# A change to a kernel

A Trainium2 kernel in Tile. Each change is traced through the code before it is run; then its result is given, and at the end why.

## The inputs

From the reference program:

~~~python
D_MODEL = 2048
BATCH = 1
SEQ = 512
DEPTH = 1
CTX_LEN = 256
GRID_W = 64
HEAD_DIM = 128
ATT_W = (3 * D_MODEL) // 4
N_Q_HEADS = ATT_W // HEAD_DIM
N_KV_HEADS = 4
Q_PER_KV = N_Q_HEADS // N_KV_HEADS
KV_W = N_KV_HEADS * HEAD_DIM
FNET_W = D_MODEL // 4
N_FNET_GROUPS = 4
FNET_GROUP = FNET_W // N_FNET_GROUPS
ROPE_THETA = 10000.0
ROPE_AXIS_DIM = HEAD_DIM // 2
ROPE_NFREQ = ROPE_AXIS_DIM // 2
Q_BLOCK = 128
EPS = 1e-6
OFF_Q = 0
OFF_K = OFF_Q + ATT_W
OFF_V = OFF_K + KV_W
OFF_ZA = OFF_V + KV_W
OFF_UB = OFF_ZA + ATT_W
OFF_ZB = OFF_UB + FNET_W
OFF_GA = OFF_ZB + FNET_W
OFF_GB = OFF_GA + D_MODEL
IN_W = OFF_GB + D_MODEL
R_ZA = 0
R_UB = OFF_UB - OFF_ZA
R_ZB = OFF_ZB - OFF_ZA
R_GA = OFF_GA - OFF_ZA
R_GB = OFF_GB - OFF_ZA
kernel_name = "hybrid_gqa_fnet_gated_dit_block"
_drawn_inputs = setup_inputs
def setup_inputs(seed: int = 0) -> dict:
    key = jax.random.key(seed)
    ks = jax.random.split(key, 16)
    f32 = jnp.float32
    nrm = lambda k, shape, s: jax.random.normal(k, shape, f32) * s
    return {
        "x": nrm(ks[0], (BATCH, SEQ, D_MODEL), 1.0),
        "c": nrm(ks[1], (BATCH, D_MODEL), 1.0),
        "ctx": nrm(ks[2], (BATCH, CTX_LEN, D_MODEL), 1.0),
        "c_ctx": nrm(ks[3], (D_MODEL,), 1.0),
        "w_ada": nrm(ks[4], (DEPTH, D_MODEL, 3 * D_MODEL), D_MODEL ** -0.5),
        "b_ada": nrm(ks[5], (DEPTH, 3 * D_MODEL), 0.01),
        "norm_g": 1.0 + nrm(ks[6], (DEPTH, D_MODEL), 0.01),
        "w_in": nrm(ks[7], (DEPTH, D_MODEL, IN_W), D_MODEL ** -0.5),
        "q_norm_g": 1.0 + nrm(ks[8], (DEPTH, HEAD_DIM), 0.01),
        "k_norm_g": 1.0 + nrm(ks[9], (DEPTH, HEAD_DIM), 0.01),
        "w_proj_a": nrm(ks[10], (DEPTH, ATT_W, D_MODEL), ATT_W ** -0.5),
        "w_proj_b": nrm(ks[11], (DEPTH, FNET_W, D_MODEL), FNET_W ** -0.5),
        "w_out": nrm(ks[12], (DEPTH, D_MODEL, D_MODEL), D_MODEL ** -0.5),
        "final_g": 1.0 + nrm(ks[13], (D_MODEL,), 0.01),
    }
def setup_inputs(seed=0):
    import zlib
    import numpy as np
    out = dict(_drawn_inputs(seed))
    spreads = {}
    factors = {'ctx': 5.043,
     'b_ada': 8.0,
     'norm_g': 8.0,
     'q_norm_g': 8.0,
     'k_norm_g': 8.0,
     'final_g': 5.567}
    for name, (base, spread) in spreads.items():
        noise = np.random.default_rng([zlib.crc32(name.encode()), seed]).standard_normal(out[name].shape)
        drawn = base * np.exp(spread * noise) if base else spread * noise
        out[name] = __import__('jax').numpy.asarray(drawn.astype(out[name].dtype))
    for name, factor in factors.items():
        out[name] = (out[name] * factor).astype(out[name].dtype)
    return out
~~~

## The kernel

This version passes the check below. Parts that the changes do not touch are left out, as marked.

~~~python
from contextlib import ExitStack
import numpy as np
import concourse.bass as bass
import concourse.tile as tile
from concourse import mybir
from concourse._compat import with_exitstack
from concourse.masks import make_identity
F32 = mybir.dt.float32
F32R = mybir.dt.float32r
ACT = mybir.ActivationFunctionType
ALU = mybir.AluOpType
AX = mybir.AxisListType
PSUM = bass.MemoryType.PSUM
DRAM = bass.MemoryType.DRAM
P = 128
D = 2048
T = 512
C = 256
KK = D // P
HD = 128
NH = 12
# ... lines 22 to 30 left out
NS = len(START)
GROUPS = [(0, 1), (1, 1), (2, 2), (4, 4), (8, 4), (12, 4)]
RAW = 4
HL, MORE_HL = 3, 2
FORMS = ("Z5", "S2", "S3", "S4")
# ... lines 36 to 42 left out
NQZ, NGATE = 3, 4
CHUNKS = (0, 2, 1, 3)
LOADED = {"P1": ("Z5",), "P2": ("S2", "S3")}
BRANCH_A, BRANCH_B = (0, 1, 2, 3, 4, 5), (6, 7)
# ... lines 47 to 50 left out
def start_pieces():
    off, r = 0, []
    for kb, nk in GROUPS:
        per = 8 // nk
        new = [(kb, nk, t, min(per, NS - t)) for t in range(0, NS, per)]
        if kb == 0:
            new = [(0, 1, 0, 2), (0, 1, 2, 6)]
# ... lines 58 to 64 left out
def block_kernel(ctx, tc, xT, ctxT, x, c_row, w_ss, w_gate, vecs, qkg, rope, dft_c, dft_s,
# ... lines 66 to 68 left out
    def region(name, side="left", **kw):
        st = ExitStack()
        return st, st.enter_context(tc.tile_pool(name=name, bufs=1, side=side, **kw))
    const = sb("const")
    hm = sb("hm", KK)
    wp = sb("wp")
    bst, bpool = region("bpool", "right")
    rc = bpool.tile([P, C], F32, name="rc")
    dsc = ctx.enter_context(tc.tile_pool(name="dsc", bufs=1, space=DRAM))
    gs = dsc.tile([KK, P], F32, name="gs")
# ... lines 79 to 82 left out
    f_d = dsc.tile([4, P, 8, 256], F32, name="f_d")
# ... lines 84 to 86 left out
    def uid(s):
        cnt[0] += 1
        return f"{s}{cnt[0]}"
    turns = {}
    def slot(pool, shape, dt=F32):
        n = turns[pool] = turns.get(pool, -1) + 1
        return pool.tile([P] + list(shape), dt, tag=f"s{n % KK}", bufs=1, name=uid("s"))
# ... lines 94 to 96 left out
        return ps.tile(list(shape), F32, tag="b1", bufs=4, name=uid("pb"))
# ... lines 98 to 101 left out
        return nc.vector.tensor_tensor(lo, src, hi.bitcast(F32), op=ALU.subtract)
    todo, ahead = [], []
    chain, left = [], [0] * 4
    raw_pools, hl_pools = [(wp, RAW, "raw", RAW)], [wp] * HL
    class Piece:
        def __init__(self, key, parts, cols, n, kind="wp", stage=None, pc=0, nxt=None, dst=None, off=False):
# ... lines 108 to 112 left out
    def start_load():
# ... lines 114 to 120 left out
        free = [p for p in raw_pools for _ in range(p[1] - used.count(p))]
# ... lines 122 to 124 left out
        for p, src in zip(free, e.parts):
            raw = p[0].tile([P, 1024], F32, tag=p[2], bufs=p[3], name=uid("wr"))[:, : e.cols]
# ... lines 127 to 133 left out
    def load_more():
        while todo and len(ahead) < 8 and start_load():
            pass
# ... lines 137 to 149 left out
    def split_piece(e):
        if e.out is not None or e.kind == "raw":
            return
        raws = [r for _, r in e.raws]
# ... lines 154 to 158 left out
        hi, lo = e.dst() if e.dst else hl_tiles()
# ... lines 160 to 162 left out
        else:
            hi, lo = hi[:, : e.cols], lo[:, : e.cols]
# ... lines 165 to 171 left out
    def get(key):
        load_more()
        turn = [e for e in ahead if not e.aside]
        assert turn[0].key == key, (turn[0].key, key)
        for e in turn[: len(hl_pools)]:
            split_piece(e)
        load_more()
        e = turn[0]
        ahead.remove(e)
        free.extend(p[0::2] for p, _ in e.raws if p in retired)
        return e.raws[0][1] if e.kind == "raw" else e.out
# ... lines 183 to 188 left out
    free, retired, home = [], [], {}
    def slot_tile(p, shape, dt):
        return p[0].tile([P] + list(shape), dt, tag=p[1], bufs=1, name=uid("s"))
    def take(shape, dt=F32, pool=None):
        p = next((p for p in free if p[0] is pool), free[0])
        free.remove(p)
        t = slot_tile(p, shape, dt)
        home[id(t)] = p, t
        return t
    def give(*ts):
        free.extend(home.pop(id(t))[0] for t in ts)
    def mm3(o, ah, al, bh, bl, start, stop, cont=False):
        nc.tensor.matmul(o, ah, bh, start=start, stop=False, skip_group_check=cont)
        nc.tensor.matmul(o, ah, bl, start=False, stop=False, skip_group_check=cont)
        nc.tensor.matmul(o, al, bh, start=False, stop=stop, skip_group_check=cont)
# ... lines 204 to 211 left out
    small = const.tile([P, 6 * KK], F32, name="small")
    nc.sync.dma_start(small, vecs)
    cvt, bada, ng = small[:, : 2 * KK], small[:, 2 * KK : 5 * KK], small[:, 5 * KK :]
    bsc1 = const.tile([P, KK], F32, name="bsc1")
    nc.vector.tensor_scalar(bsc1, bada[:, KK : 2 * KK], 1.0, None, op0=ALU.add)
    shift = const.tile([P, KK, 2], F32, name="shift")
    gain = const.tile([P, KK, 2], F32, name="gain")
    gcol = const.tile([P, KK], F32, name="gcol")
    gparts = const.tile([P, 2 * KK], F32, name="gparts")
    pairs = []
    hhi = [None] * KK
    hlo = [None] * KK
    for p in start_pieces():
        stream(("start", p), w_start[p[0] : p[0] + P * p[1]].rearrange("(p c) -> p c", p=P), p[1], p[2 + 1])
    for q in range(2):
        stream(("dfts", q), dft_s[:, q], 1024, 2, "raw")
    stream(("dftc", 0), dft_c, 256, 1, "raw")
    for w, half in ((0, 0), (0, 1), (1, 1)):
        for pc in range(8):
            stream(("kv", w, half, pc), w_kv[w, pc], 1024, 2)
    s_tiles = []
    whole = {}
    def load_form(f, h, q=None):
        if (f, h) not in whole:
            return False
        i = FORM_ROWS.index(f)
        (q or nc.sync).dma_start(whole[f, h], f_d[i, :, 4 * h : 4 * h + 4, :])
# ... lines 239 to 245 stand in the diff
        what = next(p[2] for p in PRODUCTS if p[0] == name)
        for pc in range(4):
            key = (name, g, pc)
            part = lambda i: w[CHAIN[i][0], CHAIN[i][1], pc]
            if isinstance(what, tuple):
                off = name == "P7"
                stream(key, [w[a, b, pc] for a, b in what], 1024, 2, pc=pc, nxt=part(3) if off else None, off=off)
            else:
                stream(key, [part(what)] if what in by_dve else [], 1024, 2, stage=what, pc=pc,
                       nxt=part(what + 1) if what < 2 and what + 1 not in by_dve else None)
                todo[-1].first = part(0)
    flat = lambda v: v.rearrange("p t c -> p (t c)")
    def stream_keys(g):
        stream(("K", g), k_d[g], NKEY, 1, dst=lambda: tiles(g))
        stream(("V", g), flat(v_d[g]), NKEY, KT, dst=lambda: tiles(g))
    DONE = {"P2": (0, 0), "P7": (1, 1), "Q3": (0, 1), "Q4": (1, 0)}
    for g in range(NQZ + NGATE):
        for name in ONE_GROUP:
            if (g, name) == (NQZ + NGATE - 1, "Q4"):
# ... lines 265 to 268 left out
    for i in range(2):
        stream(("b", i), flat(b_d[i]), 1024, 2, dst=lambda: tiles("b"))
    for n, j in enumerate(CHUNKS):
        for pc in BRANCH_B:
            stream(("pab", j, pc), w_pab[j, pc], 1024, 2)
        if n + 1 < NKV:
            stream_keys(n + 1)
    S = {}
    for n, j in enumerate(CHUNKS):
        for pc in BRANCH_A:
            stream(("pab", j, pc), w_pab[j, pc], 1024, 2)
    for name in OUT_GROUP:
        stream_product(name, 8, w_o[1], BY_DVE_OUT)
        if name in DONE:
            half, c = DONE[name]
            stream(("x", half, 2 + c), flat(x[half, 2 + c]), 1024, 1, "raw")
    for name in ONE_GROUP:
        stream_product(name, 9, w_o[0], BY_DVE_OUT)
        half, c = {"P2": (0, 0), "P7": (1, 1), "Q3": (1, 0)}.get(name, (0, 0))
# ... lines 288 to 310 left out
    nc.scalar.activation(ce, cvt, ACT.Exp, scale=-1.0)
# ... lines 312 to 318 left out
        acc = bank2()
# ... lines 320 to 337 left out
        acc = bank2()[:, :T]
# ... lines 339 to 354 left out
        acc = bank()
# ... lines 356 to 362 left out
    def make_h(hi, lo, src, rr, kb, j, pool, n):
        tmp = pool.tile([P, n], F32, tag="htmp", bufs=2, name=uid("ht"))
        first = nc.vector.scalar_tensor_tensor(tmp, src, gain[:, kb, j : j + 1], rr, op0=ALU.mult, op1=ALU.mult)
        nc.scalar.activation(hi, tmp, ACT.Identity, bias=shift[:, kb, j : j + 1])
# ... lines 367 to 377 left out
    def columns(acc, kb):
# ... lines 379 to 381 left out
        for i in range(2):
            turned = nc.tensor.transpose(sp[:, P * i : P * i + P], o[:, P * i : P * i + P], ident)
# ... lines 384 to 391 left out
        for _ in range(n):
            nc.tensor.matmul(wacc[:, :256], ones, src, start=True, stop=True)
    def start_work():
# ... lines 395 to 402 left out
        for p in start_pieces():
            kb, nk, t, nt = p[2:]
            wh, wl = get(("start", p))
            if t >= 0:
                for i in range(nt):
                    acc = bank()
                    c = slice(P * i, P * i + P)
                    for k in range(nk):
                        mm3(acc, wh[:, k, c], wl[:, k, c], hhi[kb + k], hlo[kb + k], k == 0, k == nk - 1)
                    keep(pt(t + i), acc, kb == 0)
                    yield 3 * nk
            else:
                if kb in begins:
                    vacc = [bank() for _ in range(4)]
                for i in range(4):
                    c = slice(P * i, P * i + P)
                    for k in range(nk):
                        mm3(vacc[i], hhi[kb + k][:, c], hlo[kb + k][:, c], wh[:, k, :], wl[:, k, :],
# ... lines 421 to 423 left out
                    yield 3 * nk
    def modulation(kb):
        acc = bank2()
        matvec(acc, [wada.pop((kb, h), None) or wada_load(kb, h) for h in range(2)])
        sp = columns(acc, kb)
        nc.vector.tensor_scalar(shift[:, kb, :], sp[:, 0, :], bada[:, kb : kb + 1], None, op0=ALU.add)
        nc.vector.tensor_scalar(gain[:, kb, :], sp[:, 1, :], bsc1[:, kb : kb + 1], ng[:, kb : kb + 1],
                                op0=ALU.add, op1=ALU.mult)
# ... lines 432 to 436 left out
    def form_row(j):
        f = pap.tile([P, 4, 256], F32, tag="f4", bufs=1, name=uid("f4"))
        v = pap.tile([P, 2, 256], F32, tag="f2", bufs=1, name=uid("f2"))
        for kb, t in ((j, f[:, 0:2, :]), (j + 8, v)):
            nc.vector.tensor_tensor(t, *(w[kb].bitcast(F32).rearrange("p (i c) -> p i c", i=2) for w in (hhi, hlo)),
                                    op=ALU.add)
        s3, z5, s2, s4 = (f[:, i, :] for i in range(4))
        nc.vector.tensor_tensor(s3, s3, z5, op=ALU.subtract)
# ... lines 445 to 451 stand in the diff
        if kb:
            modulation(kb)
        if kb % 2 == 0:
            pairs.append([hm_tile([P, 2, T], F32R, name=uid(n)) for n in ("hh", "hl")])
        hhi[kb], hlo[kb] = (t[:, kb % 2, :] for t in pairs[-1])
        ins = make_h(hhi[kb], hlo[kb], xt[:, kb, :], rx if kb else rx0[0], kb, 0, pap, T)
        if kb == 0:
            nc.scalar.copy(rx, rx0[0])
            split_piece(ahead[0])
            with tc.issue_after(ins[1].ins):
                for e in ahead[1:3]:
                    split_piece(e)
        full = max([k + n for k, n in GROUPS if k + n <= kb] or [0])
        owed = 36 * full
# ... lines 466 to 475 stand in the diff
    for t in range(4):
        nc.gpsimd.dma_start(v_d[:, :, t, :].rearrange("g p d -> p g d"), vals[:, t, :].rearrange("p (g d) -> p g d", g=4))
    hX, lX = (lambda k: hhi[k]), (lambda k: hlo[k])
    fn, fnp = region("fn")
    uh = fnp.tile([P, 4, T], F32R, name="uh")
    ul = fnp.tile([P, 4, T], F32R, name="ul")
    fch = fnp.tile([P, 2, 256], F32R, name="fch")
    fsq = fnp.tile([P, 2, 2, 2, T], F32R, name="fsq")
    def halves(g):
        u2 = fnp.tile([P, T], F32, tag="u2", bufs=2, name=uid("u2"))
        nc.vector.tensor_tensor(u2[:, :256], part[:, g, :256], part[:, g, 256:], op=ALU.add)
# ... lines 487 to 489 left out
    for q in range(2):
        split_from(get(("dfts", q)).rearrange("p (m n) -> p m n", m=2), fsq[:, 0, q], fsq[:, 1, q])
    raw = get(("dftc", 0))
    split_from(raw, fch[:, 0, :], fch[:, 1, :])
# ... lines 494 to 496 left out
    def channels(g):
        ah = fnp.tile([P, 4, 256], F32R, tag="ah", bufs=2, name=uid("ah"))
        al = fnp.tile([P, 4, 256], F32R, tag="al", bufs=2, name=uid("al"))
        for m2 in range(2):
            acc = bank()
            for i in range(2):
                mt = 2 * m2 + i
                s = slice(mt * P, (mt + 1) * P)
                mm3(acc[:, 256 * i : 256 * i + 256], uh[:, g, s], ul[:, g, s], fch[:, 0, :], fch[:, 1, :], True, True)
            split_from(acc.rearrange("p (i n) -> p i n", i=2), ah[:, 2 * m2 : 2 * m2 + 2, :], al[:, 2 * m2 : 2 * m2 + 2, :])
        AH[g] = ah, al
    def positions(g):
        ah, al = AH.pop(g)
        acc = bank()
        for e in range(2):
            o = acc[:, 256 * e : 256 * e + 256]
            n = slice(256 * e, 256 * e + 256)
            for a in range(2):
                c = slice(128 * a, 128 * a + 128)
                for r in range(2):
                    mm3(o, ah[:, 2 * e + r, c], al[:, 2 * e + r, c], fsq[:, 0, a, r, n], fsq[:, 1, a, r, n],
                        a == 0 and r == 0, a == 1 and r == 1)
        alt = lambda v: v.rearrange("p (s e) -> p e s", e=2)
        nc.vector.scalar_tensor_tensor(alt(bb[:, g, :]), acc.rearrange("p (e s) -> p e s", e=2), 1.0 / 256.0,
                                       alt(part[:, 4 + g, :]), op0=ALU.mult, op1=ALU.mult)
    crs, crp = region("cr", "right")
    def ct_load(q):
        ct = crp.tile([P, 2, C], F32, tag="ct", bufs=2, name=uid("ct"))
        nc.sync.dma_start(ct, ctxT[:, q : q + 2, :])
        return ct[:, 0, :], ct[:, 1, :]
    def gate_b(g):
        z = part[:, 4 + g, :]
        e = fnp.tile([P, T], F32, tag="sil", bufs=2, name=uid("e"))
        nc.scalar.activation(e, z, ACT.Sigmoid)
        nc.vector.tensor_tensor(z, z, e, op=ALU.mult)
# ... lines 532 to 537 left out
            channels(g + 2)
    squares(ct_load, C, rc, lambda: crp.tile([P, C], F32, tag="sq", bufs=4, name=uid("sq")),
            crp.tile([P, C], F32, name="run"))
    crs.close()
    fn.close()
    for i in range(2):
        nc.gpsimd.dma_start(b_d[i], bb[:, 2 * i : 2 * i + 2, :])
    pst.close()
# ... lines 546 to 552 stand in the diff
    kr, krp = region("kr", "right")
    ropek = krp.tile([P, 2, 4, HD], F32, name="ropek")
    gt = krp.tile([P, 2, HD], F32, name="gt")
    nc.scalar.dma_start(ropek, rope)
    nc.scalar.dma_start(gt, qkg[:, 2:4, :])
    for a in range(2):
        nc.vector.tensor_tensor(ropek[:, a], ropek[:, a], gt[:, None, a, :].broadcast_to([P, 4, HD]), op=ALU.mult)
    def context_rows(kb):
        ct = cpp.tile([P, 2, C], F32, tag="ct", bufs=2, name=uid("ct"))
# ... lines 562 to 564 left out
    def head_rstd(src, pool):
        sq = pool.tile([P, 4, HD], F32, tag="sq", bufs=1, name=uid("sq"))
        nc.scalar.activation(sq, src, ACT.Square)
        ss = pool.tile([P, 4], F32, tag="ss", bufs=2, name=uid("ss"))
        nc.vector.tensor_reduce(ss, sq, axis=AX.X, op=ALU.add)
        nc.gpsimd.tensor_scalar(ss, ss, 1.0 / HD, EPS, op0=ALU.mult, op1=ALU.add)
        nc.gpsimd.tensor_tensor(ss, ss, mhalf[:, 0:4], op=ALU.pow)
        return ss
    def key_rows(acc, t):
        rr = head_rstd(acc, krp)
        kn = krp.tile([P, 4, HD], F32, tag="kn", bufs=1, name=uid("kn"))
        if t < 4:
            cosb = ropek[:, 0, t, None, :].broadcast_to([P, 4, HD])
            nc.vector.tensor_tensor(kn, acc, cosb, op=ALU.mult)
            t2 = krp.tile([P, 4, HD], F32, tag="sq", bufs=1, name=uid("t2"))
            r5 = lambda v: v.rearrange("p h (a f j) -> p h a f j", a=2, f=2)
            for f in range(2):
                sinb = ropek[:, 1, t, None, :].broadcast_to([P, 4, HD])
                nc.vector.tensor_tensor(r5(t2)[:, :, :, f, :], r5(acc)[:, :, :, 1 - f, :],
                                        r5(sinb)[:, :, :, f, :], op=ALU.mult)
            nc.vector.tensor_tensor(kn, kn, t2, op=ALU.add)
        else:
            nc.vector.tensor_tensor(kn, acc, gt[:, None, 0, :].broadcast_to([P, 4, HD]), op=ALU.mult)
        nc.vector.tensor_tensor(kn, kn, rr[:, :, None].broadcast_to([P, 4, HD]), op=ALU.mult)
        return kn
    def key_turn(kn, t):
        s = slice(t * P, (t + 1) * P)
        tp = bank()
        for h in range(4):
            nc.tensor.transpose(tp[:, h * P : (h + 1) * P], kn[:, h, :], ident)
        kt = krp.tile([P, 4, P], F32, tag="kt", bufs=2, name=uid("kt"))
        nc.scalar.copy(kt, tp.rearrange("p (h d) -> p h d", h=4))
        nc.gpsimd.dma_start(k_d[:, :, s].rearrange("g p s -> p g s"), kt)
    keys, kn = [], None
    for which, half in ((0, 0), (0, 1), (1, 1)):
        toks = range(3 * half, 3 * half + 3) if which == 0 else (4, 5)
        b = bank2()
        accs = [b[:, :512], b[:, 512:], bank()]
        for pc in range(8):
            wh, wl = get(("kv", which, half, pc))
            if half == 0:
                context_rows(2 * pc)
            for k in range(2):
                kk = 2 * pc + k
                for a, t in zip(accs, toks):
                    s = slice(t * P, (t + 1) * P) if t < 4 else slice((t - 4) * P, (t - 3) * P)
                    xh, xl = (hhi[kk][:, s], hlo[kk][:, s]) if t < 4 else (hch[:, kk, s], hcl[:, kk, s])
                    mm3(a, xh, xl, wh[:, k, :], wl[:, k, :], kk == 0, kk == KK - 1)
            if keys and pc in (1, 3, 5):
                a, t = keys.pop(0)
# ... lines 615 to 617 left out
        for a, t in zip(accs, toks):
            a = a.rearrange("p (h d) -> p h d", h=4)
            if which == 1:
                vt = krp.tile([P, 4, P], F32, tag="kt", bufs=2, name=uid("vt"))
                nc.scalar.copy(vt, a)
                nc.gpsimd.dma_start(v_d[:, :, t, :].rearrange("g p d -> p g d"), vt)
            else:
                keys.append((a, t))
        if keys:
            kn = key_rows(*keys[0])
    kr.close()
# ... lines 629 to 647 stand in the diff
    jobs = []
    def job():
        if jobs:
# ... lines 651 to 657 stand in the diff
        def __init__(self, g, forms, new, done, tags, last=None):
            self.g, self.forms, self.new, self.done, self.tags, self.last = g, forms, new, done, tags, last
            self.acc, self.V = {}, None
        def mm(self, a, form, j, t, w, start, stop, cont=False):
            s = slice(t * P, (t + 1) * P)
            ah, al = self.forms[form][j]
            mm3(a[:, t, :], ah[:, s], al[:, s], w[0][:, j % 2, :], w[1][:, j % 2, :],
                start, stop, cont)
        def run(self, name):
            form, which = next((f, c) for n, f, _, c in PRODUCTS if n == name)
            start = which not in self.acc
            if start:
                self.acc[which] = Banks() if self.last and which == "c" else pair(self.tags[which])
            a = self.acc[which]
            if name == "Q4" and self.last:
                return self.finish(a, form)
            for pc in range(4):
                w = get((name, self.g, pc))
# ... lines 676 to 679 left out
                for f, h in between(self.g, name, pc):
                    self.forms[f][4 * h : 4 * h + 4] = split_form(whole.pop((f, h)), fm)
                job()
            sub = lambda o, x, y: nc.vector.tensor_tensor(o, x, y, op=ALU.subtract)
            if name == "P1":
                self.X = self.new()
                nc.scalar.copy(self.X, a)
            elif name == "Q5":
                self.Y = self.new()
                nc.scalar.copy(self.Y, a)
            elif name == "P2":
                self.done(0, 0, a, None)
            elif name == "Q6":
                self.V = self.new()
                sub(self.V, a, self.X)
                sub(self.Y, self.V, self.Y)
            elif name == "P7" and self.last:
# ... lines 697 to 699 left out
            elif name == "P7":
                sub(self.V, self.V, a)
                self.done(1, 1, self.V, self.V)
            elif name == "Q3":
                if not self.last:
                    sub(self.X, a, self.X)
                self.done(0, 1, a if self.last else self.X, self.X)
            elif name == "Q4":
                sub(self.Y, a, self.Y)
                self.done(1, 0, self.Y, self.Y)
        def finish(self, a, form):
            w = []
            for t in range(2):
                for j in range(8):
                    if len(w) <= j // 2:
                        w.append(get(("Q4", self.g, j // 2)))
                        job()
                        job()
                    self.mm(a, form, j, t, w[j // 2], False, j == 7, cont=True)
                self.last(self.Y, a, t)
    def gate_done(half, c, v, t):
        t = new_ev() if t is None else t
# ... lines 722 to 732 stand in the diff
    def rotations():
        gq = new_q()[:, 0, 0:2, :]
        nc.scalar.dma_start(ropeq, rope)
        nc.scalar.dma_start(gq, qkg[:, 0:2, :])
        for a in range(2):
            nc.vector.scalar_tensor_tensor(ropeq[:, a], ropeq[:, a], HD ** -0.5,
                                           gq[:, None, a, :].broadcast_to([P, 4, HD]), op0=ALU.mult, op1=ALU.mult)
    sums = shift.rearrange("p k j -> p (k j)")
    stats = gain.rearrange("p k j -> p (k j)")
    def qz_done(half, c, v, t):
        if c:
            e = pair("x" if half else "y")
            nc.scalar.activation(e, v, ACT.Tanh, scale=0.5)
            nc.vector.scalar_tensor_tensor(v, e, 1.0, v, op0=ALU.add, op1=ALU.mult)
            r = v.rearrange("p t (h d) -> p t h d", h=4)
        else:
            v = v.rearrange("p t (h d) -> p t h d", h=4)
            r, t2 = new_q(), pair("y").rearrange("p t (h d) -> p t h d", h=4)
            ss = sums[:, 8 * half : 8 * half + 8]
            r5 = lambda w: w.rearrange("p h (a f j) -> p h a f j", a=2, f=2)
            for b in range(2):
                cosb, sinb = (ropeq[:, i, 2 * half + b, None, :].broadcast_to([P, 4, HD]) for i in range(2))
                for h in range(4):
                    nc.scalar.activation(t2[:, b, h, :], v[:, b, h, :], ACT.Square,
                                         accum_out=ss[:, 4 * b + h : 4 * b + h + 1])
                nc.vector.tensor_tensor(r[:, b], v[:, b], cosb, op=ALU.mult)
                for f in range(2):
                    nc.vector.tensor_tensor(r5(t2[:, b])[:, :, :, f, :], r5(v[:, b])[:, :, :, 1 - f, :],
                                            r5(sinb)[:, :, :, f, :], op=ALU.mult)
            nc.gpsimd.tensor_scalar(ss, ss, 1.0 / HD, EPS, op0=ALU.mult, op1=ALU.add)
            nc.gpsimd.tensor_tensor(ss, ss, mhalf[:, 0:8], op=ALU.pow)
            nc.vector.tensor_tensor(r, r, t2, op=ALU.add)
            nc.vector.tensor_tensor(r, r, ss.rearrange("p (t h) -> p t h", t=2)[:, :, :, None].broadcast_to([P, 2, 4, HD]),
                                    op=ALU.mult)
# ... lines 767 to 794 stand in the diff
        nc.gpsimd.dma_start(qz[h], qz_d[h])
    def get_keys(g):
        kv[g] = get(("K", g)) + get(("V", g))
    def turn_queries(h, tq):
        for t in range(4):
            nc.tensor.transpose(tq[:, t * P : (t + 1) * P], qz[h][:, 0, t, :], ident)
        qs[h] = take((2, T), F32R)
        split_from(tq, qs[h][:, 0, :], qs[h][:, 1, :])
    LAST = NQZ + NGATE - 1
    for g in range(NQZ + NGATE):
# ... lines 805 to 816 stand in the diff
                whole["S4", 1] = new_ev().rearrange("p t (j c) -> p (t j) c", j=2)
                for h in range(2):
                    load_form("S4", h, nc.gpsimd)
# ... lines 820 to 829 stand in the diff
                hl_pools[:] = [p for p in hl_pools if not isinstance(p, int)]
# ... lines 831 to 846 stand in the diff
        for i in range(2):
            hi, lo = get(("b", i))
            bsl += [(hi[:, n, :], lo[:, n, :]) for n in range(2)]
        for n, j in enumerate(CHUNKS):
            w = [get(("pab", j, pc)) for pc in BRANCH_B]
            for t in range(4):
# ... lines 853 to 859 stand in the diff
                    mm3(acc, hi[:, s], lo[:, s], w[k // 2][0][:, k % 2, :], w[k // 2][1][:, k % 2, :], k == 0, k == 3)
                    if k < 3:
                        yield
                nc.scalar.copy(y[:, t % 2, :], acc)
                yield
        give(*kept.pop("b"))
    fl = filler()
    def fill(n):
        for _ in range(n):
            next(fl, None)
    probs, pts, branch = {}, {}, {}
    NSTEP = 4 * NH
    def scores(i):
        h, t = divmod(i, 4)
# ... lines 874 to 880 stand in the diff
        nc.vector.tensor_reduce(mx[:, 0:1], sc[:, :NKEY], axis=AX.X, op=ALU.max, negate=True)
        probs[i] = take((NKEY,))
        nc.scalar.activation(probs[i], sc[:, :NKEY], ACT.Exp, bias=mx[:, 0:1], accum_out=mx[:, 1:2])
        nc.vector.reciprocal(mx[:, 2:3], mx[:, 1:2])
        z = qz[h][:, 1, t, :]
        nc.scalar.mul(z, z, mx[:, 2:3])
        if t == 3:
# ... lines 888 to 894 stand in the diff
            pts[i // 2] = [atp.tile([P, KT, 256], F32R, tag=n, bufs=2, name=uid(n)) for n in ("pth", "ptl")]
        c = slice((i % 2) * P, (i % 2) * P + P)
        split_from(tp[:, :NKEY].rearrange("p (k q) -> p k q", k=KT), *(w[:, :, c] for w in pts[i // 2]))
        give(p)
    def values(half):
        h, second = divmod(half, 2)
        vh, vl = kv[h // GQ][2:]
        pth, ptl = pts.pop(half)
        av = b1()
        for k in range(KT):
            mm3(av[:, :256], vh[:, k, :], vl[:, k, :], pth[:, k, :], ptl[:, k, :], k == 0, k == KT - 1)
        for t in range(2):
            nc.tensor.transpose(av[:, 256 + t * P : 256 + (t + 1) * P], qz[h][:, 1, 2 * second + t, :], ident)
        if not second:
            branch[h] = take((2, T))
        at, zt = (branch[h][:, i, 256 * second : 256 * second + 256] for i in range(2))
        nc.scalar.copy(zt, av[:, 256:])
        nc.vector.scalar_tensor_tensor(at, av[:, :256], 0.5, zt, op0=ALU.mult, op1=ALU.mult)
        if second:
            if h % 2 == 0:
                S[h // 2] = [take((2, T), F32R) for _ in range(2)]
            split_from(branch[h][:, 0, :], *(w[:, h % 2, :] for w in S[h // 2]))
# ... lines 917 to 932 stand in the diff
        if i % 2 == 1 and i >= 3:
# ... lines 934 to 954 stand in the diff
        tp = pair(tag)
        for b in range(2):
            for t in range(4):
                c = slice((2 * i + b) * P, (2 * i + b + 1) * P)
                nc.tensor.transpose(tp[:, b, t * P : (t + 1) * P], merged[j, t // 2][:, t % 2, c], ident)
        if i == 0:
            raws[j] = [take((4, 256)) for _ in range(2)]
        else:
            give(*(merged[j, h] for h in range(2) if id(merged[j, h]) in home))
        for h in range(2):
            nc.scalar.copy(raws[j][h][:, 2 * i : 2 * i + 2, :], tp[:, :, 256 * h : 256 * h + 256])
    def form(name, h):
        (a11, a21), (a12, a22) = raws[h], raws.get(h + 2, (None, None))
# ... lines 968 to 970 left out
        elif name == "Z5":
            nc.vector.tensor_tensor(a21, a21, a22, op=ALU.subtract)
            dead = [a21]
        elif name == "S2":
            nc.vector.tensor_tensor(a11, a11, a22, op=ALU.add)
        elif name == "S4":
            nc.vector.tensor_tensor(a12, a12, a11, op=ALU.subtract)
            dead = [a11, a12]
        elif name == "A22":
            dead = [a22]
        src = {"A11": a11, "S3": a11, "S2": a11, "Z5": a21, "A12": a12, "S4": a12, "A22": a22}[name]
        hi, lo = take((4, 256), F32R), take((4, 256), F32R)
        split_from(src, hi, lo)
        mf[name][4 * h : 4 * h + 4] = rows4(hi, lo)
        held[name, h] = hi, lo
        give(*dead)
    def form_job(name, h):
        return lambda: form(name, h)
    extra = [p[:1] + (1,) + p[1:] + (1,) for p in free[:3]]
    del free[:3]
    raw_pools += extra
    for n, j in enumerate(CHUNKS):
        if n == 3:
            retired += extra
            for p in extra:
                raw_pools.remove(p)
                if not any(q == p for e in ahead for q, _ in e.raws):
# ... lines 998 to 1025 stand in the diff
            jobs.extend(form_job(f, 1) for f in ("Z5", "S2", "S4", "A22"))
        else:
            jobs[:] = turned + jobs
            jobs.extend(form_job(f, j % 2) for f in (("A11", "S3"), ("A12", "Z5", "S2", "S4", "A22"))[j // 2])
    give(*(t for pc in BRANCH_A for t in S[pc]))
    o, gates, fgs = {}, {}, {}
    def load_rows(g):
        for l, src in ((gates, gs.rearrange("(o k) p -> o (k p)", o=1)), (fgs, final_g)):
            l[g] = take((2, 512))
            nc.scalar.dma_start(l[g], src[:, 1024 * g : 1024 * g + 1024].broadcast_to([P, 1024]))
    row = lambda l, j: l[j // 2][:, j % 2, None, :].broadcast_to([P, 2, 512])
    ssq = const.tile([P, 4, 5], F32, name="ssq")
    nc.vector.memset(ssq, 0.0)
    new_o = lambda: take((2, 512))
    squared = take((1024,))
    def squares_of(v, t, i):
        nc.scalar.activation(squared[:, : v.shape[-1]], v, ACT.Square, accum_out=ssq[:, t, i : i + 1])
    def finish_chunk(half, j):
# ... lines 1044 to 1046 left out
        nc.vector.tensor_tensor(t, t, row(fgs, j), op=ALU.mult)
    def prepare(t, half, j):
        o[half, j] = t
        nc.vector.tensor_tensor(t, t, row(gates, j), op=ALU.mult)
        nc.vector.tensor_tensor(t, get_x(half, j), t, op=ALU.subtract)
    def out_done(half, j, v, t):
        if (half, j) == (0, 1):
            tmp = new_o()
            nc.vector.tensor_tensor(tmp, v, row(gates, j), op=ALU.mult)
            nc.vector.tensor_tensor(t, t, tmp, op=ALU.add)
            for i in range(2):
                squares_of(t[:, i, :], i, j)
            for i in range(2):
                scale_early(i)
            return
        t = new_o() if t is None else t
        nc.vector.tensor_tensor(t, v, row(gates, j), op=ALU.mult)
        o[half, j] = t
        nc.vector.tensor_tensor(t, t, get_x(half, j), op=ALU.add)
        jobs.extend([lambda: finish_chunk(half, j)])
# ... lines 1067 to 1087 left out
    class Rms:
        def __init__(self, t):
            self.t, self.r = t, const.tile([P, 2], F32, tag="r", bufs=4, name=uid("r"))
        def add(self):
# ... lines 1092 to 1096 left out
        def scale(self, j, act=False):
# ... lines 1098 to 1105 left out
    def last(Y, a, t):
        while jobs:
            job()
        tmp = new_o()[:, 0, :]
        half = [(slice(0, 256), 0), (slice(256, 512), 4)]
        def weigh(c):
            nc.vector.tensor_tensor(tmp[:, c], a[:, t, c], gates[0][:, 0, c], op=ALU.mult)
        def add(c, i):
            nc.vector.tensor_tensor(Y[:, t, c], tmp[:, c], Y[:, t, c], op=ALU.add)
            squares_of(Y[:, t, c], 2 + t, i)
        if t == 0:
            for c, i in half:
                weigh(c)
                add(c, i)
            return
        with tc.manual_schedule(engines={mybir.EngineType.DVE, mybir.EngineType.Activation}):
            r2, r3 = Rms(2), Rms(3)
            for c, _ in half:
                weigh(c)
            r2.add()
            r2.root()
            for c, i in half:
                add(c, i)
            r2.turn()
            r2.scale(1)
            r2.scale(2)
            r2.scale(3, True)
            r3.add()
            r3.root()
            r2.scale(0)
            r3.turn()
            r3.scale(3, True)
            r3.scale(1)
            r3.scale(2, True)
            r3.scale(0)
    def free_form(name):
        for h in range(2):
# ... lines 1143 to 1152 stand in the diff
            prepare(last_group.X, 0, 1)
        elif name == "Q4":
            prepare(last_group.Y, 1, 0)
        last_group.run(name)
        free_form(next(f for n, f, _, _ in PRODUCTS if n == name))
        if name == "P1":
            load_rows(0)
    while jobs:
        job()
# ... lines 1162 to 1177 left out
def _layout(x, c, ctx, c_ctx, w_ada, b_ada, norm_g, w_in, q_norm_g, k_norm_g, w_proj_a, w_proj_b, w_out, final_g):
    A = lambda v: np.ascontiguousarray(v)
    x, ctx, w_ada, w_in = (np.asarray(v)[0] for v in (x, ctx, w_ada, w_in))
    w_pa, w_pb, w_o = (np.asarray(v)[0] for v in (w_proj_a, w_proj_b, w_out))
    col = lambda v: np.asarray(v).reshape(KK, P).T
    rope, dft_c, dft_s = _constants()
    d = {}
    d["xT"] = A(x.T.reshape(KK, P, T).transpose(1, 0, 2))
    d["ctxT"] = A(ctx.T.reshape(KK, P, C).transpose(1, 0, 2))
    wk = w_ada.reshape(KK, P, 3, KK, P)
    d["w_ss"] = A(wk[:, :, :2].transpose(3, 1, 0, 2, 4).reshape(KK, P, KK, 2 * P))
    d["w_gate"] = A(w_ada[:, 2 * D :].reshape(2, 1024, KK, P).transpose(0, 2, 3, 1).reshape(2 * KK, P, 1024))
    d["c_row"] = A(np.asarray(c))
# ... lines 1191 to 1228 left out
~~~

## The check

Each version is built for the chip and then run in the instruction-level simulator with its race detector on. The run must end, and the outputs must be finite and agree with the reference within bounds. A version can fail by a data race, a semaphore race, a deadlock, NaN or inf, wrong values, a read of memory that it has not written, or a refusal by the build. The simulator fills memory that was never written with NaN and refuses most reads of bytes that still belong to an earlier tile. Tile gives a tile its slot at its first write; tiles of one tag take their slots in the order in which the code first writes them, while other ready work may be reordered; a deadlock over slots is found when the kernel is built.

## Change 1, to the kernel above

~~~diff
--- before.py
+++ after.py
@@ -239,7 +239,7 @@
         return True
     kept = {}
     def tiles(key):
-        new = [take((1024,), F32R, fm) for _ in range(2)]
+        new = [take((1024,), F32R) for _ in range(2)]
         kept.setdefault(key, []).extend(new)
         return new
     def stream_product(name, g, w, by_dve):
@@ -445,7 +445,11 @@
         nc.vector.tensor_tensor(z5, z5, v[:, 1, :], op=ALU.subtract)
         nc.vector.tensor_tensor(s2, s3, v[:, 1, :], op=ALU.add)
         nc.vector.tensor_tensor(s4, v[:, 0, :], s2, op=ALU.subtract)
-        nc.gpsimd.dma_start(f_d[:, :, j, :].rearrange("f p c -> p f c"), f)
+        made.append((j, f))
+    made = []
+    def keep_row():
+        j, f = made.pop()
+        nc.scalar.dma_start(f_d[:, :, j, :].rearrange("f p c -> p f c"), f)
     work = start_work()
     done = 0
     for kb in range(KK):
@@ -466,10 +470,14 @@
         lim = min(owed, done + 48)
         while done < lim:
             done += next(work)
+        if kb > 10:
+            keep_row()
         if kb >= 10:
             form_row(kb - 10)
-    form_row(6)
-    form_row(7)
+    for j in (6, 7):
+        keep_row()
+        form_row(j)
+    keep_row()
     pa.close()
     for _ in work:
         pass
@@ -546,7 +554,12 @@
     bbst.close()
     rp = ctx.enter_context(tc.tile_pool(name="rp", bufs=1, reuse_waits="tile"))
     chain += [rp.tile([P, 1024], F32, name=f"R{pc}") for pc in range(4)]
-    raw_pools.append((rp, 2, "raw", 2))
+    raw_pools += [(rp, 1, f"raw{i}", 1) for i in range(2)]
+    fm = ctx.enter_context(tc.tile_pool(name="fm", bufs=1, reuse_waits="tile"))
+    for i, f in enumerate(FORMS):
+        for h in range(2):
+            if (i, h) < (3, 1):
+                whole[f, h] = slot(fm, (4, 256))
     cp, cpp = region("cp", "right")
     hch = cpp.tile([P, KK, C], F32R, name="hch")
     hcl = cpp.tile([P, KK, C], F32R, name="hcl")
@@ -629,19 +642,29 @@
     cp.close()
     bst.close()
     pss.close()
-    fm = ctx.enter_context(tc.tile_pool(name="fm", bufs=1, reuse_waits="tile"))
+    fm2 = ctx.enter_context(tc.tile_pool(name="fm2", bufs=1, reuse_waits="tile"))
+    fms = [fm2 if i >= 7 else p for i, p in enumerate([fm] * KK)]
+    turn_fm = [7]
     evs, evp = region("evp", "right", reuse_waits="tile")
     new_ev = lambda: evp.tile([P, 2, 512], F32, tag="ev", bufs=4, name=uid("ev"))
     qzs, qzp = region("qzp", "right", reuse_waits="tile")
-    psg, psp = region("psg", None, space=PSUM, reuse_waits="tile")
-    psum = [psp]
+    psp = ctx.enter_context(tc.tile_pool(name="psp", bufs=1, space=PSUM, reuse_waits="tile"))
+    last_y = [0]
     rows4 = lambda hi, lo: [(hi[:, j, :], lo[:, j, :]) for j in range(4)]
     def split_form(src, pool):
-        hi, lo = slot(pool, (4, 256), F32R), slot(pool, (4, 256), F32R)
+        pair_of = []
+        for _ in range(2):
+            i = turn_fm[0] % KK
+            turn_fm[0] += 1
+            pair_of.append(slot_tile((fms[i], f"s{i}"), (4, 256), F32R))
+        hi, lo = pair_of
         split_from(src, hi, lo)
         return rows4(hi, lo)
     def pair(tag):
-        return psum[-1].tile([P, 2, 512], F32, tag=tag, bufs=2, name=uid(tag))
+        if tag == "y":
+            last_y[0] += 1
+            return psp.tile([P, 2, 512], F32, tag=f"y{last_y[0] % 2}", bufs=1, name=uid(tag))
+        return psp.tile([P, 2, 512], F32, tag=tag, bufs=2, name=uid(tag))
     forms = {"A11": [(hhi[j][:, :256], hlo[j][:, :256]) for j in range(8)],
              "A12": [(hhi[j + 8][:, :256], hlo[j + 8][:, :256]) for j in range(8)],
              "A22": [(hhi[j + 8][:, 256:], hlo[j + 8][:, 256:]) for j in range(8)]}
@@ -651,7 +674,7 @@
             jobs.pop(0)()
     class Banks:
         def __init__(self):
-            self.b = [pair("y") for _ in range(2)]
+            self.b = [pair("x") for _ in range(2)]
         def __getitem__(self, i):
             return self.b[i[1]][i[0], 0, i[2]]
     class Group:
@@ -722,11 +745,8 @@
         g = group.g - NQZ
         nc.scalar.activation(t, v, ACT.Sigmoid)
         nc.scalar.dma_start(g_d[g // 2, half, 2 * (g % 2) + c], t.rearrange("p t c -> p (t c)"))
-    for i, f in enumerate(FORMS):
+    for f in FORMS:
         forms[f] = [None] * 8
-        for h in range(2):
-            if (i, h) < (3, 1):
-                whole[f, h] = slot(fm, (4, 256))
     ropeq = qzp.tile([P, 2, 4, HD], F32, name="ropeq")
     def new_q():
         return qzp.tile([P, 2, 4, HD], F32, tag="q", bufs=1, name=uid("q"))
@@ -767,28 +787,21 @@
         for b in range(2):
             nc.scalar.dma_start(qz_d[4 * group.g : 4 * group.g + 4, :, c, 2 * half + b, :].rearrange("h p d -> p h d"),
                                 r[:, b])
-    crow = None
-    def silu_of_row(half):
-        row = gvp.tile([P, 1024], F32, tag="crow", bufs=1, name=uid("crow"))
-        nc.scalar.dma_start(row, c_row[:, 1024 * half : 1024 * half + 1024].broadcast_to([P, 1024]))
-        e = flat(new_ev())
-        nc.scalar.activation(e, row, ACT.Tanh, scale=0.5)
-        nc.vector.scalar_tensor_tensor(row, e, 1.0, row, op0=ALU.add, op1=ALU.mult)
-        return row
+    crow = [None]
+    def load_row(half):
+        crow[0] = rp.tile([P, 1024], F32, tag="raw1", bufs=1, name=uid("crow"))
+        nc.scalar.dma_start(crow[0], c_row[:, 1024 * half : 1024 * half + 1024].broadcast_to([P, 1024]))
+    def silu_of_row():
+        e = take((1024,))
+        nc.scalar.activation(e, crow[0], ACT.Tanh, scale=0.5)
+        nc.vector.scalar_tensor_tensor(crow[0], e, 1.0, crow[0], op0=ALU.add, op1=ALU.mult)
+        give(e)
     def ask_gate(q):
         todo.insert(0, Piece(("gate", q), [w_gate[q]], 1024, 1, "raw"))
         todo[0].aside = True
     def use_gate(q):
-        if not any(e.key == ("gate", q) for e in ahead):
-            jobs.insert(0, lambda: use_gate(q))
-            return
         w = get_aside(("gate", q))
-        nc.vector.scalar_tensor_tensor(w, w, 0.5, crow, op0=ALU.mult, op1=ALU.mult, accum_out=gparts[:, q : q + 1])
-    def finish_jobs():
-        for _ in range(16):
-            load_more()
-            job()
-        assert not jobs
+        nc.vector.scalar_tensor_tensor(w, w, 0.5, crow[0], op0=ALU.mult, op1=ALU.mult, accum_out=gparts[:, q : q + 1])
     qz, qs, kv = {}, {}, {}
     def load_head(h):
         qz[h] = take((2, 4, HD))
@@ -805,12 +818,7 @@
         if g == NQZ:
             qzs.close()
             gvs, gvp = region("gvp", "right", reuse_waits="tile")
-            raw_pools.append((gvp, 1, "raw", 1))
-        if g in (NQZ, NQZ + 2):
-            finish_jobs()
-            crow = silu_of_row((g - NQZ) // 2)
-            for q in range(8 * (g - NQZ), 8 * (g - NQZ) + KK):
-                jobs += [lambda q=q: ask_gate(q), lambda: None, lambda q=q: use_gate(q)]
+            raw_pools.append((gvp, 2, "raw", 2))
         group = Group(g, forms, new_ev, qz_done if g < NQZ else gate_done, {"a": "x", "b": "y", "c": "x"})
         for name in ONE_GROUP:
             if g == 0 and name == "P2":
@@ -820,10 +828,11 @@
             if (g, name) == (0, "Q5"):
                 hl_pools += range(MORE_HL)
                 rotations()
+            elif (g, name) == (LAST, "P7"):
+                raw_pools.pop()
+                raw_pools.remove((rp, 1, "raw1", 1))
             elif (g, name) == (LAST, "Q3"):
-                finish_jobs()
-                raw_pools.pop()
-                free += [(fm, f"s{i % KK}") for i in range(7, 7 + KK)]
+                free += [(fms[i % KK], f"s{i % KK}") for i in range(7, 7 + KK)]
                 for h in range(2):
                     load_head(h)
             elif (g, name) == (LAST, "Q4"):
@@ -831,16 +840,15 @@
                 get_keys(0)
                 jobs.append(lambda: turn_queries(0, pair("y")[:, 0, :]))
             group.run(name)
-    nc.vector.tensor_tensor(gcol, gparts[:, :KK], gparts[:, KK:], op=ALU.add)
-    nc.vector.tensor_tensor(gcol, gcol, bada[:, 2 * KK :], op=ALU.add)
-    nc.gpsimd.dma_start(gs.rearrange("k p -> p k"), gcol)
     gvs.close()
     evs.close()
-    psg.close()
     free += [(hm, f"s{(9 + i) % KK}") for i in range(KK)]
     ats_, atp = region("atp", "right", reuse_waits="tile")
-    psa_, psa = region("psa", None, space=PSUM, reuse_waits="tile")
-    b1 = lambda: psa.tile([P, 512], F32, tag="b1", bufs=1, name=uid("pb"))
+    turned_y = last_y[0] % 2
+    both = pair("y")
+    fill_acc, b1 = both[:, 0, :], lambda: both[:, 1, :]
+    assert not any(p[0] is gvp or p[2] == "raw1" for e in ahead for p, _ in e.raws)
+    load_row(0)
     ybs, S = {}, {}
     def filler():
         bsl = []
@@ -853,7 +861,7 @@
                 if t % 2 == 0:
                     y = chain[2 * n + t // 2].rearrange("p (t c) -> p t c", t=2) if n < 2 else take((2, 512))
                     ybs[j, t // 2] = y
-                acc = psa.tile([P, 512], F32, tag="acc", bufs=1, name=uid("pf"))
+                acc = fill_acc
                 s = slice(t * P, t * P + P)
                 for k in range(4):
                     hi, lo = bsl[k]
@@ -874,7 +882,7 @@
         kh, kl = (k[:, 0, :] for k in kv[h // GQ][:2])
         s = slice(t * P, (t + 1) * P)
         qh, ql = qs[h][:, 0, s], qs[h][:, 1, s]
-        sc = psa.tile([P, 1024], F32, tag="sc", bufs=2, name=uid("sc"))
+        sc = flat(pair("x"))
         for a, b in ((0, 512), (512, 768)):
             mm3(sc[:, a:b], qh, ql, kh[:, a:b], kl[:, a:b], True, True)
         mx = stats[:, 4 * (i % 4) : 4 * (i % 4) + 4]
@@ -888,7 +896,7 @@
             give(qs.pop(h))
     def turn(i):
         p = probs.pop(i)
-        tp = psa.tile([P, 1024], F32, tag="tp", bufs=1, name=uid("tp"))
+        tp = flat(psp.tile([P, 2, 512], F32, tag=f"y{turned_y}", bufs=1, name=uid("tp")))
         for k in range(KT):
             nc.tensor.transpose(tp[:, k * P : (k + 1) * P], p[:, k * P : (k + 1) * P], ident)
         if i % 2 == 0:
@@ -917,16 +925,28 @@
             give(branch.pop(h), qz.pop(h))
             if h % GQ == GQ - 1:
                 give(*kept.pop(h // GQ))
+    def products(j, accs):
+        for pc in BRANCH_A:
+            wh, wl = get(("pab", j, pc))
+            sh, sl = S[pc]
+            for t in range(4):
+                s = slice(t * P, (t + 1) * P)
+                for k in range(2):
+                    mm3(accs[t // 2][:, t % 2, :], sh[:, k, s], sl[:, k, s], wh[:, k, :], wl[:, k, :],
+                        pc == 0 and k == 0, pc == BRANCH_A[-1] and k == 1)
+                yield pc, t
     filled = 0
     for i in range(NSTEP + 2):
         h, t = divmod(i, 4)
         if i < NSTEP:
             if t == 2 and h + 2 < NH:
                 load_head(h + 2)
+            if i == 4:
+                silu_of_row()
             if i % 12 == 8 and i // 12 + 1 < NKV:
                 get_keys(i // 12 + 1)
             scores(i)
-        want = 60 * (i + 1) // NSTEP if i < NSTEP else 64
+        want = min(3 + 61 * (i + 1) // NSTEP, 64)
         if want > filled:
             fill(1)
             filled += 1
@@ -934,21 +954,33 @@
             values((i - 3) // 2)
         if 1 <= i <= NSTEP:
             turn(i - 1)
+        if i % 3 == 2 and i < NSTEP:
+            if i > 2:
+                use_gate(i // 3 - 1)
+            ask_gate(i // 3)
         if t == 2 and h + 1 < NH:
             turn_queries(h + 1, b1())
         if want > filled:
             fill(want - filled)
             filled = want
-    fill(1)
+        if i == NSTEP - 1:
+            fill(1)
+            first_sums = [pair("x") for _ in range(2)]
+            first = products(CHUNKS[0], first_sums)
+        if i >= NSTEP - 1:
+            next(first)
+            next(first)
+    use_gate(KK - 1)
+    load_row(1)
+    silu_of_row()
     ats_.close()
-    psa_.close()
-    psum.append(ctx.enter_context(tc.tile_pool(name="psm", bufs=1, space=PSUM, reuse_waits="tile")))
     gp = ctx.enter_context(tc.tile_pool(name="gp", bufs=1, side="right", reuse_waits="tile"))
     free += [(gp, f"s{i}") for i in range(6)]
     def load_gate(which, half, j):
         t = take((2, 512), pool=gp)
         nc.gpsimd.dma_start(t, g_d[which, half, j].rearrange("p (t c) -> p t c", t=2))
         return t
+    m = -1
     raws, merged, mf, comb = {}, {}, {n: [None] * 8 for n in ("A11", "A12", "A22") + FORMS}, {}
     held = {}
     def turn_merged(j, i, tag):
@@ -998,28 +1030,33 @@
                     free.append(p[0::2])
         gb = [load_gate(1, h, j) for h in range(2)]
         ga = [load_gate(0, h, j) for h in range(2)]
-        accs = [pair("yx"[n % 2]) for _ in range(2)]
-        for pc in BRANCH_A:
-            wh, wl = get(("pab", j, pc))
-            sh, sl = S[pc]
-            for t in range(4):
-                s = slice(t * P, (t + 1) * P)
-                for k in range(2):
-                    mm3(accs[t // 2][:, t % 2, :], sh[:, k, s], sl[:, k, s], wh[:, k, :], wl[:, k, :],
-                        pc == 0 and k == 0, pc == BRANCH_A[-1] and k == 1)
+        accs = [pair("xy"[n % 2]) for _ in range(2)] if n else first_sums
+        for pc, t in products(j, accs) if n else first:
+            if t < 3:
+                continue
             if pc:
                 job()
-            if pc in (2, 3):
-                y = ybs[j, pc - 2]
-                nc.vector.tensor_tensor(y, gb[pc - 2], y, op=ALU.mult)
-                give(gb[pc - 2])
-                gb[pc - 2] = y
+            if pc > 3:
+                y = ybs[j, pc - 4]
+                nc.vector.tensor_tensor(y, gb[pc - 4], y, op=ALU.mult)
+                give(gb[pc - 4])
+                gb[pc - 4] = y
+            m += 1
+            if 3 <= m < 19:
+                use_gate(KK + m - 3)
+            if m < 16:
+                ask_gate(KK + m)
+            if m == 19:
+                nc.vector.tensor_tensor(gcol, gparts[:, :KK], gparts[:, KK:], op=ALU.add)
+                nc.vector.tensor_tensor(gcol, gcol, bada[:, 2 * KK :], op=ALU.add)
+                nc.gpsimd.dma_start(gs.rearrange("k p -> p k"), gcol)
+                raw_pools.append((rp, 1, "raw1", 1))
         for h in range(2):
             nc.vector.tensor_tensor(ga[h], accs[h], ga[h], op=ALU.mult)
             nc.vector.tensor_tensor(gb[h], ga[h], gb[h], op=ALU.add)
             merged[j, h] = gb[h]
         give(*ga)
-        turned = [lambda j=j, i=i, n=n: turn_merged(j, i, "yx"[n % 2]) for i in range(2)]
+        turned = [lambda j=j, i=i, n=n: turn_merged(j, i, "xy"[n % 2]) for i in range(2)]
         if n == 3:
             waiting = jobs[:]
             jobs[:] = [lambda: load_rows(1), lambda: None] + turned + [form_job("A12", 1)] + waiting
@@ -1143,10 +1180,10 @@
             give(*held.pop((name, h)))
     more = (free.pop(0), free.pop(0))
     hl_pools.append(more)
-    out_group = Group(8, mf, new_o, lambda half, c, v, t: out_done(half, 2 + c, v, t), {"a": "y", "b": "x", "c": "y"})
+    out_group = Group(8, mf, new_o, lambda half, c, v, t: out_done(half, 2 + c, v, t), {"a": "x", "b": "y", "c": "x"})
     for name in OUT_GROUP:
         out_group.run(name)
-    last_group = Group(9, mf, new_o, out_done, {"a": "y", "b": "x", "c": "y"}, last)
+    last_group = Group(9, mf, new_o, out_done, {"a": "x", "b": "y", "c": "x"}, last)
     for name in ONE_GROUP:
         if name == "Q3":
             nc.scalar.activation(mhalf[:, 8:9], ssq[:, 0, 2:3], ACT.Sqrt)
~~~

### Trace

1. The hunks in order.
 - `tiles` takes from `free[0]` instead of preferring `fm`.
 - `form_row` appends `(j, f)` to `made`. `keep_row` issues the `f_d` DMA one row later, on the scalar queue.
 - `rp` gets tags `raw0` and `raw1`. `fm` opens earlier and holds the seven `whole` tiles.
 - `fm2` holds slots 7 to 15. `psp` replaces `psg`, `psa` and `psm`, with `y` split into `y0` and `y1`. `Banks` uses `x`.
 - `crow` moves into `raw1`. The gate products move from the gate groups into attention and the merge loop. `gvp` becomes two raw slots.
 - `both`, `fill_acc`, `b1`, `sc` and `tp` come from `psp`.
 - The `products` generator starts at i=47. Tags `x` and `y` swap later, and `raw1` returns at m=19.

2. Rows: does the one-buffer `f4` tile still hold the right row?
 - kb=10 only runs `form_row(0)`. kb=11 runs `keep_row()` (row 0), then `form_row(1)`. kb=15 sends row 4 and makes row 5.
 - The tail sends 5, makes 6, sends 6, makes 7, sends 7. `made` never holds two entries.
 - Each DMA precedes the next first write of `f4`, so the slot is released in order, and all eight rows are sent before `pa.close()`. `load_form` reads `f_d`, a tile of `dsc`, so Tile orders it behind those writes.

3. `fm` numbering.
 - `(i, h) < (3, 1)` admits seven pairs, so `slot` gives s0 to s6. `turn_fm` starts at 7: `fms[7..15]` is `fm2`, and index 16 wraps to `fm` s0.
 - `free` gains `fms[i % KK]` for i=7..22, which is fm2 s7–s15 and fm s0–s6. Each is the pool that really owns the tag.

4. Space: seven 4 KiB tiles now coexist with `cp` and `kr`.
 - That phase holds hm 64, wp about 40 (split tiles are in left-out code), rp 24, fm 28, hch and hcl 32, ct and temporaries about 6, and kr about 13 KiB: about 207 plus constants.
 - The later phase of the passing code, counted the same way, holds hm 64, wp 40, rp 24, fm 64, evp 16 and qzp 8: 216. The 207 exceeds neither that nor what the build accepted. After the change fm plus fm2 is still 64, and `gvp` stays at 8 KiB.

5. PSUM: a `[P,2,512]` F32 tile is 4 KiB, two banks. Tag `x` with bufs 2 takes four banks and `y0` and `y1` take two each: eight in all, which is the capacity the Trainium skill's PSUM page gives. `pss` is closed before `psp` opens.

6. Could alternating `y0`/`y1` wait on a live tile?
 - A qz group asks for `y` for accumulator `b`, then in `qz_done(0,0)` (t2), `qz_done(0,1)` (e) and `qz_done(1,0)` (t2). `qz_done(1,1)` uses `x`.
 - The `t2` temporaries take the tag opposite to `b`, and `e` takes `b`'s own tag. For Q3, `sub(self.X, a, self.X)` is issued before `qz_done` asks for `e`. The `PRODUCTS` table is left out, so which product closes `b` is unseen, but only one long-lived `y` exists with a short-lived neighbour.
 - Gate groups ask for only `b`, and the last one adds the query turn.

7. Attention banks.
 - `turned_y = last_y[0] % 2` is read before `both = pair("y")` increments, so `both` owns the other tag. `tp` reuses `y{turned_y}` with bufs 1, as the old `tp` did.
 - `fill_acc` is the first bank of `both` and `b1()` the second, so the filler's open sum is not in the zero region that a `b1` matmul clears.
 - Can a later start in `b1` overtake the read of an earlier one? Both are accesses to one tile, and Tile adds the write-after-read wait. GpSimd touches none of these.

8. Generator at the end of attention.
 - i=0 wants 3+61//48 = 4 fills, i=24 wants 34, i=47 wants 64, and `fill(1)` finishes the filler. It has 4×4×4 = 64 yields, so number 65 runs its `give`.
 - `first_sums` then takes both `x` slots, after `scores(47)`. i=47, 48 and 49 each advance two yields: pc 0 complete and pc 1 at t=0,1. `S[0]` and `S[1]` come from heads 0 to 3, long done. `S[5]` is made by `values(23)` at i=49, before the merge loop asks for it.
 - n=1 asks for two `y` tiles, and `both` and `tp` have had their last use.

9. Gate indices.
 - In attention i=2 asks 0; i=5 uses 0 and asks 1; i=47 uses 14 and asks 15. `use_gate(KK - 1)` follows, then `load_row(1)`.
 - First use of `crow` at i=5 comes after `load_row(0)` and `silu_of_row()` at i=4. The second row is a new `raw1` tile, written only after the old one's readers finish.
 - In the merge loop n=0 contributes pc 1..5, so m runs 0..4, then 5..10, 11..16, 17..22. m=0 asks 16, m=3 uses 16, m=15 asks 31, m=18 uses 31. m=19 is in n=3 at pc=2, sums `gparts` and sends `gs`.
 - `load_rows(1)` is queued after that loop, so its read of `gs` follows the write. Every column 0..31 of `gparts` is written before the sum.
 - `raw1` returns to the streams at m=19, after the last read of `crow`.

10. Is a gate piece always loaded when `use_gate` asks?
 - The old check `if not any(e.key == ("gate", q) ...` is gone, and `use_gate` now calls `get_aside` directly. Raw slots in attention are wp 4 plus raw0: five.
 - After the filler's first gets, K1 and V1 are split and five unsplit pieces could fill all five. No `get` happens between i=2 and i=5.
 - If gate 0 found no slot, the build would stop inside `get_aside`. Its body, and the rule by which `start_load` counts used slots, are left out, so this stays open. For later gates the slot freed by one use is taken by the piece at the head of `todo`.
 - A gate held in an `extra` slot at n=3 also depends on `get_aside` returning retired slots.

11. Raw slots at closing.
 - At LAST P7, `raw_pools.pop()` removes the gvp entry, which is last, and `raw1` is removed. At most eight pieces are ahead then, and the eight gets of P7 and Q3, and more of Q4, drain them, so the assert on `gvp` and `raw1` holds.

12. Output tags: group c of the last group takes two `x` tiles through `Banks`; a is `x` and b is `y`. This is the old arrangement with names exchanged, and a ends at P2. The merge uses `x`, `y`, `x`, `y` for n=0..3, so each turn's tag equals its own chunk's finished accumulators.

13. Weighing: no race, wrong index or early read follows from the printed lines. The riskiest new access is `b1` beside the open `fill_acc` sum, closed by their separate banks and Tile's tracking of `both`. The remaining doubt is the gate load of step 10, which would show as a build stop. The forecast is a pass.

Verdict before the run: it passes the check (chance of passing: 66 in 100).

### Result

The version passed the check. It also gave the right result on a Trainium2 chip.

## Why change 1 passed

A near version deadlocked:

~~~text
DeadlockException: Deadlock detected!
Tile s1092_7435 (needed by I-7436, InstDMACopy from kernel.py::808) is waiting for a slot of tag 's9' of pool 'fm2' (bufs=1); all of that tag's slots are held by s951_6515.
Tile crow1289_8811 (needed by I-8812, InstDMACopy from kernel.py::793) is waiting for a slot of tag 'raw1' of pool 'rp' (bufs=1); all of that tag's slots are held by crow960_6584.
Tile wr1107_7530 (needed by I-7531, InstDMACopy from kernel.py::127) is waiting for a slot of tag 'raw0' of pool 'rp' (bufs=1); all of that tag's slots are held by wr1032_7011.
[cut]
~~~

From that version to this one:

~~~diff
--- before.py
+++ after.py
@@ -675,5 +675,5 @@
     class Banks:
         def __init__(self):
-            self.b = [pair("y") for _ in range(2)]
+            self.b = [pair("x") for _ in range(2)]
         def __getitem__(self, i):
             return self.b[i[1]][i[0], 0, i[2]]
@@ -829,4 +829,7 @@
                 hl_pools += range(MORE_HL)
                 rotations()
+            elif (g, name) == (LAST, "P7"):
+                raw_pools.pop()
+                raw_pools.remove((rp, 1, "raw1", 1))
             elif (g, name) == (LAST, "Q3"):
                 free += [(fms[i % KK], f"s{i % KK}") for i in range(7, 7 + KK)]
@@ -835,7 +838,4 @@
             elif (g, name) == (LAST, "Q4"):
                 hl_pools[:] = [p for p in hl_pools if not isinstance(p, int)]
-                raw_pools.pop()
-                raw_pools.remove((rp, 1, "raw1", 1))
-                load_row(0)
                 get_keys(0)
                 jobs.append(lambda: turn_queries(0, pair("y")[:, 0, :]))
@@ -846,8 +846,8 @@
     ats_, atp = region("atp", "right", reuse_waits="tile")
     turned_y = last_y[0] % 2
-    last_y[0] += 1
     both = pair("y")
     fill_acc, b1 = both[:, 0, :], lambda: both[:, 1, :]
-    silu_of_row()
+    assert not any(p[0] is gvp or p[2] == "raw1" for e in ahead for p, _ in e.raws)
+    load_row(0)
     ybs, S = {}, {}
     def filler():
@@ -942,6 +942,6 @@
             if t == 2 and h + 2 < NH:
                 load_head(h + 2)
-            if i % 3 == 0:
-                ask_gate(i // 3)
+            if i == 4:
+                silu_of_row()
             if i % 12 == 8 and i // 12 + 1 < NKV:
                 get_keys(i // 12 + 1)
@@ -955,6 +955,8 @@
         if 1 <= i <= NSTEP:
             turn(i - 1)
-        if i % 3 == 0 and i:
-            use_gate(i // 3 - 1)
+        if i % 3 == 2 and i < NSTEP:
+            if i > 2:
+                use_gate(i // 3 - 1)
+            ask_gate(i // 3)
         if t == 2 and h + 1 < NH:
             turn_queries(h + 1, b1())
@@ -969,4 +971,5 @@
             next(first)
             next(first)
+    use_gate(KK - 1)
     load_row(1)
     silu_of_row()
~~~

The easiest place to break is the split of the `y` tag in attention. `pair` counts first, then names `y{last_y[0] % 2}` with `bufs=1`. The order `turned_y = last_y[0] % 2`, then `both = pair("y")`, adds one between them, so `both` owns one tag and `tp` the other, `y{turned_y}`. `fill_acc` and `b1` are the two 2 KiB halves of `both`, so they sit in different banks, and the separate tag lets each `tp` come and go while `both` stays live.

The near version had `last_y[0] += 1` between those lines. Two increments return the same parity, so `both` and `tp` shared one tag with one slot. `turn(0)` needs that slot for `tp`; `both` cannot be released before its last use; yet `values` uses `b1()` only after reading `pts`, which `turn` fills from `tp`. That is a cycle by the code and by the rule that a `bufs=1` slot is held until its last access.

The printed message is cut and names no PSUM tag. Its waits are likely downstream: `s1092_7435` for a query head's slot, `crow1289_8811` for the row `crow960_6584` still held, and `wr1107_7530` for `raw0`. The same diff also moved the row load, gate order and `Banks`; their separate effects are not run.

The trace in hindsight. Step 7 decided it: "so `both` owns the other tag" is exactly the property the near version lost. Recounted: 64 filler yields, want of 4, 34 and 64 at i=0, 24 and 47, m running 0 to 22, and gates 0 to 15 then 16 to 31 all agree with the code. Step 10 left a gate load open, because `get_aside` and `start_load` are left out; the pass settles it for this schedule, as it settles the assert of step 11. Step 4 used estimated totals, and steps 6, 10, 11 and 12 rested partly on left-out lines such as `PRODUCTS` and the loader. Step 7 did not say that sharing the tag would deadlock through `values` needing `turn`.

To carry over. When a tile name alternates by a counter and each name has one slot, compute the parity at every place that names the tag, and check that a tile held for a whole phase never shares its tag with a tile which that phase needs in order to finish.
